# A change to a kernel

A Trainium2 kernel in raw Bass. Each change is traced through the code before it is run; then its result is given, and at the end why.

## The inputs

From the reference program:

~~~python
D_MODEL = 1024
BATCH = 1
SEQ = 256
DEPTH = 2
CHUNK = 64
Q_BLOCK = 128
HEAD_DIM = 64
EPS = 1e-6
ROPE_THETA = 500000.0
ROPE_DIMS = HEAD_DIM // 4
A_HEADS = 4
A_VDIM = 2 * HEAD_DIM
B_HEADS = 8
B_LEFT_CHUNKS = 8
B_BAND = (B_LEFT_CHUNKS + 1) * CHUNK
REL_CLIP = 128
C_HEADS = 8
BRANCH_WIDTH = 512
N_BRANCH = 3
PEER_HEADS = 8
N_KEYS = 128
N_EXPERTS = N_KEYS * N_KEYS
PEER_QDIM = 256
PEER_HALF = PEER_QDIM // 2
PEER_TOPK = 16
PEER_TOKEN_BLOCK = 128
A_QK_W = A_HEADS * 2 * HEAD_DIM
A_V_W = A_HEADS * A_VDIM
B_W = B_HEADS * HEAD_DIM
C_W = C_HEADS * HEAD_DIM
GATE_W = N_BRANCH * D_MODEL
SPLIT_SIZES = (A_QK_W, A_QK_W, A_V_W, B_W, B_W, B_W, C_W, C_W, C_W, GATE_W)
SPLIT_POINTS = tuple(int(v) for v in np.cumsum(SPLIT_SIZES)[:-1])
IN_COLS = sum(SPLIT_SIZES)
kernel_name = 'hybrid_diff_band_stickbreak_peer'
_drawn_inputs = setup_inputs
def setup_inputs(seed: int = 0) -> dict:
    key = jax.random.key(seed)
    ks = jax.random.split(key, 20)
    nrm = lambda k, shape, sc: jax.random.normal(k, shape, jnp.float32) * sc
    gain = lambda k, shape: 1.0 + 0.02 * jax.random.normal(k, shape, jnp.float32)
    return {
        'x': nrm(ks[0], (BATCH, SEQ, D_MODEL), 1.0),
        'norm1_g': gain(ks[1], (DEPTH, D_MODEL)),
        'w_in': nrm(ks[2], (DEPTH, D_MODEL, IN_COLS), D_MODEL ** -0.5),
        'a_qnorm_g': gain(ks[3], (DEPTH, HEAD_DIM)),
        'a_knorm_g': gain(ks[4], (DEPTH, HEAD_DIM)),
        'lam_q1': nrm(ks[5], (DEPTH, HEAD_DIM), 0.1),
        'lam_k1': nrm(ks[6], (DEPTH, HEAD_DIM), 0.1),
        'lam_q2': nrm(ks[7], (DEPTH, HEAD_DIM), 0.1),
        'lam_k2': nrm(ks[8], (DEPTH, HEAD_DIM), 0.1),
        'a_subln_g': gain(ks[9], (DEPTH, A_VDIM)),
        'b_qnorm_g': gain(ks[10], (DEPTH, HEAD_DIM)),
        'b_knorm_g': gain(ks[11], (DEPTH, HEAD_DIM)),
        'b_rel_bias': nrm(ks[12], (DEPTH, B_HEADS, 2 * REL_CLIP + 1), 0.1),
        'w_branch': nrm(ks[13], (DEPTH, N_BRANCH, BRANCH_WIDTH, D_MODEL), BRANCH_WIDTH ** -0.5),
        'w_out': nrm(ks[14], (DEPTH, D_MODEL, D_MODEL), D_MODEL ** -0.5),
        'norm2_g': gain(ks[15], (DEPTH, D_MODEL)),
        'peer_wq': nrm(ks[16], (DEPTH, D_MODEL, PEER_HEADS * PEER_QDIM), D_MODEL ** -0.5),
        'peer_subkeys': nrm(ks[17], (DEPTH, 2, PEER_HEADS, N_KEYS, PEER_HALF), PEER_HALF ** -0.5),
        'peer_u': nrm(ks[18], (DEPTH, N_EXPERTS, D_MODEL), D_MODEL ** -0.5),
        'peer_v': nrm(ks[19], (DEPTH, N_EXPERTS, D_MODEL), PEER_HEADS ** -0.5),
    }
def setup_inputs(seed=0):
    import zlib
    import numpy as np
    out = dict(_drawn_inputs(seed))
    spreads = {}
    factors = {'b_qnorm_g': 4.161, 'b_knorm_g': 4.197}
    for name, (base, spread) in spreads.items():
        noise = np.random.default_rng([zlib.crc32(name.encode()), seed]).standard_normal(out[name].shape)
        drawn = base * np.exp(spread * noise) if base else spread * noise
        out[name] = __import__('jax').numpy.asarray(drawn.astype(out[name].dtype))
    for name, factor in factors.items():
        out[name] = (out[name] * factor).astype(out[name].dtype)
    return out
~~~

## The kernel

This version passes the check below. Parts that the changes do not touch are left out, as marked.

~~~python
import math
from contextlib import ExitStack
import numpy as np
import concourse.bass as bass
from concourse import mybir
D, T, LAYERS = 1024, 256, 2
P = 128
TT = T // P
KC = D // P
HD = 64
A_HEADS, B_HEADS, C_HEADS = 4, 8, 8
PEER_HEADS, KEYS, TOPK = 8, 128, 16
REL = 128
SLOTS, SLOT = 4, 1024
N_QKV, N_GATE, N_BR, N_OUT, N_WQ = 36, 24, 12, 8, 16
N_STREAM = N_QKV + N_GATE + N_BR + N_OUT + N_WQ
PAIRS = KEYS // 2
EARLY = 20
FILL = PAIRS - EARLY
N_EARLY = 2 * EARLY
N_LAYER = N_STREAM + 4 * PAIRS
N_POOL = N_EARLY + 2 * FILL + SLOTS
# ... lines 23 to 31 stand in the diff
N_USED = 27 + 12 + 6 + 8
UP_ORDER = (2, 0, 1)
BLOCKS = (6, 7, 0, 1, 3, 4, 8, 2, 5)
STEP_SLOTS = (2, 1) * 8
STEP_FROM = [sum(STEP_SLOTS[:i]) for i in range(17)]
EPS = 1e-6
SCALE = HD ** -0.5
NEG = -1e30
C_N1, C_N2, C_SUB, C_LAMI, C_OML, C_COS, C_SIN = 0, 8, 16, 17, 18, 19, 35
# ... lines 41 to 49 left out
    def __init__(self, sem, per_layer, start=0):
        self.sem, self.per_layer, self.start = sem, per_layer, start
    def at(self, layer, n):
        return layer * self.per_layer + (self.start + n)
# ... lines 54 to 56 left out
    def one(self, ins):
        self.n += 1
def build(nc, x_in, stream, w_u, w_v, subk, params, bias_in, out):
# ... lines 60 to 67 left out
    with ctx:
# ... lines 69 to 81 left out
        gains = sb("gains", [P, LAYERS, 16])
# ... lines 83 to 105 left out
        ps = ctx.enter_context(nc.psum_tensor("ps", [P, 8, 512], F))
# ... lines 107 to 151 left out
        G = view(0, KEYS, T)
# ... lines 153 to 165 left out
        fill_mm = Signal(sem("fill_mm"), 2 * FILL)
        fill_gelu = Signal(sem("fill_gelu"), FILL)
        fill_used = Signal(sem("fill_used"), FILL, 2)
        kept_done = Signal(sem("kept_done"), GROUPS, 4)
# ... lines 170 to 176 left out
        x_ready = [Signal(sem(f"x_ready{n}"), 16) for n in range(4)]
# ... lines 178 to 184 left out
        normT_mm = Signal(sem("normT_mm"), 8)
# ... lines 186 to 189 left out
        qkv_ev = Signal(sem("qkv_ev"), 18)
# ... lines 191 to 206 left out
        score_mm = Signal(sem("score_mm"), 16)
        smax_ready = Signal(sem("smax_ready"), 16)
# ... lines 209 to 238 left out
        hot_ready = Signal(sem("hot_ready"), GROUPS)
        hot_weighted = Signal(sem("hot_weighted"), GROUPS)
        g_mm = Signal(sem("g_mm"), GROUPS, 4)
        g_ready = Signal(sem("g_ready"), GROUPS)
        low_copied = Signal(sem("low_copied"), GROUPS)
# ... lines 244 to 250 left out
        def used(n):
            if n < N_QKV:
                cb, k = n // 4, n % 4
                return (qkv_mm, 2 * cb + 2) if k == 3 else (w_used, 3 * cb + k + 1)
# ... lines 255 to 260 left out
            n -= N_BR
            if n < N_OUT:
                return (wout_mm, 2 * (n // 4) + 2) if n % 4 == 3 else (w_used, 39 + 3 * (n // 4) + n % 4 + 1)
            n -= N_OUT
            return (pq_mm, n // 2 + 1) if n % 2 else (w_used, 45 + n // 2 + 1)
        def x_tile(n):
            return x[:, n % 2, (n // 2) * 512:(n // 2 + 1) * 512]
        def h_tile(h, n):
            return h[:, 4 * (n // 2):4 * (n // 2) + 4, (n % 2) * P:(n % 2 + 1) * P]
        def by_head(i):
            return (i % 8) // 4, i % 4
        def fill_key(pair):
            return KEYS - N_EARLY - 2 * (pair + 1)
        def c_heads(c):
            if c < 2:
                return 1, c, [c + 2 * j for j in range(4)]
            par_, g = (c - 2) % 2, (c - 2) // 2
            return 0, par_, [par_ + 4 * g, par_ + 4 * g + 2]
        block = ctx.enter_context(nc.Block())
        @block.sync
        def _(sp):
            def load_x(n):
                sp.dma_start(x_tile(n), x_in[:, n % 2, (n // 2) * 512:(n // 2 + 1) * 512]).then_inc(x_ready[n].sem, 16)
# ... lines 284 to 287 left out
            for layer in range(LAYERS):
                def load_stream(r, k):
                    load(layer, r * SLOTS + (k + 1 - SLOTS), k,
                         stream[bass.ds(r * SLOTS + (layer * N_STREAM + k), 1), :, :].rearrange("a p n -> p (a n)"))
# ... lines 292 to 296 left out
                with sp.Fori(1, N_STREAM // SLOTS) as r:
# ... lines 298 to 304 left out
                for i in range(SLOTS):
                    load_u(KEYS - N_EARLY + i, N_STREAM + i + 1 - SLOTS, i)
                with sp.Fori(1, N_EARLY // SLOTS) as r:
                    for i in range(SLOTS):
                        load_u(r * SLOTS + (KEYS - N_EARLY + i), r * SLOTS + (i + 1 - SLOTS), i, early_ready)
                for n in range(2 * FILL):
# ... lines 311 to 315 left out
                with sp.Fori(2, N_EARLY // SLOTS) as r:
                    for i in range(SLOTS):
                        load_v(r * SLOTS + (KEYS - N_EARLY + i), r * SLOTS + (N_V + i + 1 - SLOTS), i)
                with sp.Fori(0, 2 * FILL // SLOTS) as r:
                    for i in range(SLOTS):
                        load_v(r * SLOTS + i, r * SLOTS + (N_V + N_EARLY + i + 1 - SLOTS), i)
            for n in range(4):
                sp.wait_ge(x_ready[n].sem, x_ready[n].at(LAYERS, 16))
                sp.dma_start(out[:, n % 2, (n // 2) * 512:(n // 2 + 1) * 512], x_tile(n)).then_inc(stored, 16)
            sp.wait_ge(stored, 64)
        @block.gpsimd
        def _(pool):
# ... lines 328 to 344 left out
            with pool.Fori(0, LAYERS) as layer:
                for n in range(4):
                    pool.wait_ge(x_ready[n].sem, x_ready[n].at(layer, 16))
# ... lines 348 to 375 left out
                with pool.Fori(0, N_POOL // SLOTS) as r:
                    for i in range(SLOTS):
                        pool.wait_ge(hi_ready.sem, hi_ready.at(layer, r * SLOTS + (N_STREAM + i + 1)))
# ... lines 379 to 385 left out
        def _(pe):
            mm = nc.tensor.matmul
            for s in (v_mm, g_mm):
                pe.sem_inc(s.sem, s.start)
            def product(out_, left, right, start, stop, group=False):
                mm(out_, left[0], right[0], start=start, stop=False, skip_group_check=group)
                mm(out_, left[0], right[1], start=False, stop=False, skip_group_check=group)
                return mm(out_, left[1], right[0], start=False, stop=stop, skip_group_check=group)
            pe.wait_ge(constants, 1)
            def transposes(dst, src, count):
# ... lines 396 to 406 stand in the diff
                    mm(ps[:, (7, 0)[which], 0:T], ones, diag[:].rearrange("p t q -> p (t q)"), start=True, stop=True
                       ).then_inc(spread_mm.sem, 1)
                def by_token(lhs, bank, n0, signal, first_wait, lhs_wait=lambda k, t: None, after=lambda k: None):
                    for k in range(4):
                        pe.wait_ge(w_ready.sem, w_ready.at(layer, n0 + k + 1))
                        for t in range(TT):
                            lhs_wait(k, t)
                            if k == 0:
# ... lines 415 to 422 left out
                        if k < 3:
                            last.then_inc(w_used.sem, 1)
                        after(k)
                def by_feature(bank, n0, signal, parts=(0, 1)):
                    for c2 in parts:
                        pe.wait_ge(w_ready.sem, w_ready.at(layer, n0 + c2 + 1))
                        for kc in range(KC):
                            last = product(ps[:, bank, c2 * T:(c2 + 1) * T],
# ... lines 431 to 437 stand in the diff
                def side_tile(n, ten, t):
                    bank = 4 + (n % 4 if n < 10 else n % 2)
                    if n == 3:
                        pe.wait_ge(spread_ready.sem, spread_ready.at(layer, 1))
                    if n >= 10:
                        pe.wait_ge(side_ev.sem, side_ev.at(layer, max(10, n - 1)))
                    transposes(ps[:, bank, :], tok[:, ten, t, :], 4).then_inc(side_mm.sem, 1)
                def c_transposes(ten):
                    for t in range(TT):
                        pe.wait_ge(qkv_ev.sem, qkv_ev.at(layer, 2 * (ten - 4) + t + 1))
# ... lines 448 to 452 left out
                def c_scores(c):
# ... lines 454 to 456 left out
                    for j, h in enumerate(heads):
                        rows = slice(64 * par_, 64 * par_ + 64)
                        last = mm(ps[:, 4 + c % 4, j * n:(j + 1) * n],
# ... lines 460 to 462 left out
                def c_later(c):
# ... lines 464 to 468 left out
                    last = mm(ps[:, 6 + c % 2, :], from_here, ce[:, c, :], start=True, stop=(kt == 1))
                    if kt == 0:
                        g = (c - 2) // 2
                        last = mm(ps[:, 6 + c % 2, :].rearrange("p (h q) -> p h q", h=2)[:, :, P:T], ones,
# ... lines 473 to 475 left out
                def c_out(o):
                    pe.wait_ge(a_ready.sem, a_ready.at(layer, 6))
                    pe.wait_ge(qkv_ev.sem, qkv_ev.at(layer, 14))
                    for h in range(4 * o, 4 * o + 4):
                        par_, rows = h % 2, slice(64 * (h % 2), 64 * (h % 2) + 64)
                        at = ((h // 2) % 2) * T
                        mm(ps[rows, 6 + o, at:at + T], vals[:, 2, 0, h * HD:(h + 1) * HD],
                           cz[:, 2 + par_ + 2 * (h // 4), ((h // 2) % 2) * T:((h // 2) % 2 + 1) * T],
                           start=True, stop=False)
                        last = mm(ps[rows, 6 + o, at + P:at + T], vals[:, 2, 1, h * HD:(h + 1) * HD],
                                  cz[:, par_, (h // 2) * P:(h // 2 + 1) * P], start=False, stop=True)
                    last.then_inc(cout_mm.sem, 1)
                def score(i):
                    t, ch = by_head(i)
# ... lines 490 to 504 stand in the diff
                    10: ((c_scores, 0), (c_scores, 1)), 11: ((c_scores, 2), (c_scores, 3)),
                    12: ((c_scores, 4),), 13: ((c_scores, 5),),
                    17: ((ab_transposes, 0),), 21: ((c_later, 0),), 22: ((c_later, 1), (ab_transposes, 1)),
                    23: ((c_later, 2),), 24: ((c_later, 3),),
                    25: ((c_later, 4), (ab_transposes, 2)), 26: ((c_later, 5),),
                    29: ((ab_transposes, 3),), 31: ((c_out, 0), (c_out, 1)),
                    32: ((first_score, 0),), 34: ((first_score, 1),),
                }
                for cb in range(9):
                    def bank_free(t):
                        if cb >= 2:
                            pe.wait_ge(qkv_ev.sem, qkv_ev.at(layer, 2 * cb + t - 3))
# ... lines 517 to 523 stand in the diff
                def gate_slot(n):
                    g, c2 = n // 2, n % 2
                    if g < 2:
                        pe.wait_ge(yc_ready.sem, yc_ready.at(layer, 2))
                    elif c2 == 0:
                        pe.wait_ge(gate_ev.sem, gate_ev.at(layer, g - 1))
                    by_feature(6 + g % 2, N_QKV + 2 * g, gate_mm, (c2,))
                def prob_transposes(i):
                    t, _ = by_head(i)
# ... lines 533 to 539 left out
                def mix(i):
                    t, ch = by_head(i)
                    pe.wait_ge(probT_ready.sem, probT_ready.at(layer, i + 1))
                    if i == 0:
                        pe.wait_ge(qkv_ev.sem, qkv_ev.at(layer, 18))
                    if i >= 8 and ch == 0:
                        pe.wait_ge(ya_normed.sem, ya_normed.at(layer, t + 1))
                    if i < 8:
                        for kt in range(t + 1):
                            last = mm(ps[:, t, ch * P:(ch + 1) * P], ptr[:, i % 2, kt * P:(kt + 1) * P],
                                      vals[:, 0, kt, ch * P:(ch + 1) * P], start=(kt == 0), stop=(kt == t))
                    else:
                        for c in range(2):
                            h = 2 * ch + c
                            for kt in range(t + 1):
                                at = (c * (t + 1) + kt) * P
                                last = mm(ps[64 * c:64 * c + 64, t, ch * P:(ch + 1) * P],
                                          vals[:, 1, kt, h * HD:(h + 1) * HD], ptr[:, i % 2, at:at + P],
# ... lines 558 to 567 stand in the diff
                    if i:
                        mix(i - 1)
                mix(15)
                for t in range(TT):
                    pe.wait_ge(ya_normed.sem, ya_normed.at(layer, t + 1))
                    pe.wait_ge(probT_ready.sem, probT_ready.at(layer, 15 + t))
                    transposes(ps[:, 4 + t, :], yan[:, t, :], 4).then_inc(yaT_mm.sem, 1)
                for u in range(12):
                    n = N_QKV + N_GATE + u
# ... lines 577 to 596 left out
                def between_outputs(k):
                    if k == 1:
                        norm_transposes(out_added, (0, 1))
                for c in range(2):
                    by_token((m_hi, m_lo), lambda t: 4 + 2 * c + t, N_STREAM - N_WQ - N_OUT + 4 * c, wout_mm,
                             lambda t: None,
                             merged_wait if c == 0 else lambda k, t: None, between_outputs if c else lambda k: None)
                norm_transposes(out_added, (2, 3))
                def first_query(tile, half):
                    n = N_STREAM - N_WQ + 2 * tile
# ... lines 607 to 619 left out
                for n in range(N_WQ // 2):
# ... lines 621 to 624 left out
                    by_feature(4 + n % 4, N_STREAM - N_WQ + 2 * n, pq_mm, (0, 1) if n >= 2 else (1,))
# ... lines 626 to 628 left out
                for n in range(8):
                    pe.wait_ge(pq_ready.sem, pq_ready.at(layer, 2 * n + 2 if n < 4 else 8))
                    for q in range(4):
                        ch = (n % 4) * 4 + q
                        last = mm(ps[:, n, q * P:(q + 1) * P], pqT[:, ch, (n // 4) * P:(n // 4 + 1) * P],
# ... lines 634 to 650 left out
                with pe.Fori(0, EARLY // 2 - 1) as r:
# ... lines 652 to 661 left out
                def gate_group(n, k):
                    pe.wait_ge(hot_weighted.sem, hot_weighted.at(layer, n + 1))
                    pe.wait_ge(kept_done.sem, kept_done.at(layer, n - 1))
                    for q in range(4):
                        last = mm(ps[:, 4 * k + q // 2, (q % 2) * T:(q % 2 + 1) * T], hot[k][:, q, 0, :],
# ... lines 667 to 676 left out
                    pe.wait_ge(fill_used.sem, fill_used.at(layer, u - 1))
                    for e in range(2):
                        fill_slot(u, k, e)
                        for at, n, hot_at in groups:
                            if at == e:
                                gate_group(n, hot_at)
                pe.wait_ge(early_gelu.sem, early_gelu.at(layer, EARLY - 1))
                fill_slot(0, 0, 0)
                fill_slot(0, 0, 1)
# ... lines 686 to 695 stand in the diff
                    for e in range(2):
                        pe.wait_ge(signal.sem, signal.at(layer, n + (e + 1)))
                        for t in range(TT):
                            for half in range(2):
                                last = product(ps[:, 4 + 2 * t + half, :],
                                               [w[:, k, e * T + t * P:e * T + (t + 1) * P] for w in (wgt_hi, wgt_lo)],
                                               [w[:, 2 * k + e, half * 512:(half + 1) * 512] for w in (w_hi, w_lo)],
                                               start=(first and e == 0), stop=False,
                                               group=True)
                    last.then_inc(v_mm.sem, 1)
                pe.wait_ge(kept_done.sem, kept_done.at(layer, GROUPS))
                for p in range(2):
                    expert_out(p, p, N_POOL - SLOTS + 2 * p, early_ready, first=(p == 0))
                with pe.Fori(1, PAIRS // 2 - 1) as it:
                    for k in range(2):
                        expert_out(it * 2 + k, k, it * SLOTS + (N_V + 2 * k))
                expert_out(PAIRS - 2, 0, N_DVE - 4)
                pe.wait_ge(wgt_ready.sem, wgt_ready.at(layer, PAIRS))
                pe.wait_ge(w_ready.sem, w_ready.at(layer, N_DVE))
                for n in range(4):
                    t, half = n % 2, n // 2
                    for e in range(2):
                        last = product(ps[:, 4 + 2 * t + half, :],
                                       [w[:, 1, e * T + t * P:e * T + (t + 1) * P] for w in (wgt_hi, wgt_lo)],
# ... lines 720 to 725 stand in the diff
            own = Count()
            for s in (hi_ready, early_gelu):
                act.sem_inc(s.sem, s.start)
            act.dma_start(gains[:], params[:, :, 0:16].rearrange("l p n -> p l n")).then_inc(gains_loaded, 16)
            act.wait_ge(constants, 1)
            with act.Fori(0, LAYERS) as layer:
                def load_small():
                    act.wait_ge(wgt_ready.sem, wgt_ready.at(layer, 0))
# ... lines 734 to 739 left out
                def split(n):
                    if n < SLOTS:
                        act.wait_ge(v_mm.sem, v_mm.at(layer, n // 2 - 1))
                    else:
                        sig, count = used(n - SLOTS)
                        act.wait_ge(sig.sem, sig.at(layer, count))
                    w = w_loaded[n % SLOTS]
                    act.wait_ge(w.sem, w.at(layer, 16 * (n // SLOTS + 1)))
                    f(w_hi[:, n % SLOTS, :], raw[:, n % SLOTS, :], ACT.Copy).then_inc(hi_ready.sem, 1)
                def square_sums(done):
                    for t in range(TT):
                        done(t)
                        f(nsq[:, t, :], x[:, t, :], ACT.Square, accum_out=ssq[:, t:t + 1]
                          ).then_inc(squared.sem, 1)
                def round_h(n):
                    f(h_tile(hT_hi, n), htmp[:, n, :].rearrange("p (a b) -> p a b", a=4), ACT.Copy
                      ).then_inc(hT_hi_ready.sem, 1)
                def round_tiles(which, tiles):
                    for n in tiles:
                        act.wait_ge(gained.sem, gained.at(layer, 4 * which + n + 1))
                        round_h(n)
# ... lines 761 to 770 stand in the diff
                def rows_ready(t):
                    for n in (t, t + 2):
                        act.wait_ge(x_ready[n].sem, x_ready[n].at(layer, 16))
                square_sums(rows_ready)
                act.wait_ge(lam_sum.sem, lam_sum.at(layer, 1))
                f(lam[:, 2:4], lam[:, 0:2], ACT.Exp).then_inc(lam_exp.sem, 1)
                normed = {0: 0, 1: 1, 3: 2, 4: 3}
                where = {0: tok[:, 0], 1: tok[:, 1], 2: vals[:, 0], 3: tok[:, 2], 4: tok[:, 3],
                         5: vals[:, 1], 6: tok[:, 4], 7: tok[:, 5], 8: vals[:, 2]}
                def take_block(cb):
                    block = BLOCKS[cb]
                    for t in range(TT):
                        bank = 2 * (cb % 2) + t
                        act.wait_ge(qkv_mm.sem, qkv_mm.at(layer, 2 * cb + t + 1))
                        if cb == 0:
# ... lines 786 to 789 left out
                        f(where[block][:, t, :], ps[:, bank, :], ACT.Copy, scale=rstd[:, t:t + 1]).then_inc(qkv_ev.sem, 1)
# ... lines 791 to 828 left out
                    13: ((take_c_scores, 4), (take_c_scores, 5)),
                    14: ((c_exponents, 0),), 15: ((c_exponents, 1),), 16: ((c_logs, 0),), 17: ((c_logs, 1),),
                    18: ((take_ab_transposes, 0),), 23: ((c_weights, 0), (take_ab_transposes, 1)),
                    24: ((c_weights, 1),), 25: ((c_weights, 2),), 26: ((c_weights, 3), (take_ab_transposes, 2)),
                    27: ((c_weights, 4),), 28: ((c_weights, 5),),
                    30: ((take_ab_transposes, 3),), 32: ((take_c_out, 0), (take_c_out, 1)),
                }
                for n in range(N_QKV):
# ... lines 837 to 843 stand in the diff
                    if n % 4 == 3:
                        take_block(n // 4)
                def after_gates(i):
                    for n in range(STEP_FROM[i], STEP_FROM[i + 1]):
                        split(N_QKV + n + SLOTS)
                def take_probT(i):
                    t, _ = by_head(i)
                    n = (1 if i < 8 else 2) * (t + 1) * P
# ... lines 852 to 859 left out
                def exponents_of(i):
                    t, _ = by_head(i)
                    act.wait_ge(smax_ready.sem, smax_ready.at(layer, i + 1))
# ... lines 863 to 890 left out
                for n in range(N_STREAM - N_WQ - N_OUT - N_BR, N_STREAM - N_WQ):
                    split(n + SLOTS)
                    if n == N_STREAM - N_WQ - 3:
                        round_tiles(1, (0, 1))
                round_tiles(1, (2, 3))
# ... lines 896 to 900 left out
                for n in range(N_WQ // 2):
                    if n < 6:
                        for k in range(2):
                            split(N_STREAM - N_WQ + 2 * n + k + SLOTS)
                    if n == 7:
                        for e in range(2):
                            split_e(e, N_STREAM // SLOTS, *used(N_STREAM - SLOTS + e))
# ... lines 908 to 922 left out
                def early_pair(q, k, rnd, first=False, between=()):
                    for e in range(2):
                        sig, count = used(N_STREAM - 2 + e) if first else (early_mm, q)
# ... lines 926 to 930 left out
                    f(G[:, at:at + 2, :] if first else G[:, bass.ds(q * 2 + at, 2), :],
                      ps[:, 2 + k, :].rearrange("p (a b) -> p a b", a=2), ACT.Gelu).then_inc(early_gelu.sem, 1)
                def early_pairs(q0, count):
                    with act.Fori(0, count // 2) as r:
                        for k in range(2):
                            early_pair(r * 2 + (q0 + k), 1 - k, r + (N_STREAM // SLOTS + (q0 + k + 1) // 2))
# ... lines 937 to 939 left out
                early_pair(0, 0, N_STREAM // SLOTS, first=True)
                early_pairs(1, EARLY - 4)
                early_pair(EARLY - 3, 1, N_STREAM // SLOTS + (EARLY - 2) // 2, between=range(TT))
                early_pair(EARLY - 2, 0, N_STREAM // SLOTS + (EARLY - 1) // 2)
                def fill_split(n, sig, count):
                    split_e(n % SLOTS, (N_STREAM + N_EARLY + n) // SLOTS, sig, count)
# ... lines 946 to 981 left out
                for u in range(FILL):
                    for e in range(2):
                        if e == 1:
                            take_hidden(u)
                        for at, n in groups_of(u):
                            if at == e:
                                copy_low(n)
                                if 2 <= n + 1 < GROUPS:
                                    weigh_hot(n + 1)
                        fill_split(2 * u + e + 4, fill_mm, 2 * u + e + 1)
                with act.Fori(1, PAIRS // 2) as it:
                    for k in range(2):
                        for e in range(2):
                            split_e(2 * k + e, it + (N_STREAM + N_EARLY + 2 * FILL) // SLOTS, v_mm, it * 2 + (k - 1))
# ... lines 996 to 999 left out
        def _(dve):
            v = nc.vector
            own = Count()
            for s in (wgt_ready, w_ready, fill_used, kept_done):
                dve.sem_inc(s.sem, s.start)
            dve.wait_ge(constants, 1)
            dve.wait_ge(gains_loaded, 16)
            dve.sem_inc(seen_dve, 1)
            for layer in range(LAYERS):
                def split(n, layer=layer):
                    for i in n:
# ... lines 1011 to 1017 stand in the diff
                        gain = gains[:, layer, at:at + 4]
# ... lines 1019 to 1025 stand in the diff
                                        h_tile(hT_hi, n).bitcast(F), ALU.subtract).then_inc(hT_ready.sem, 1)
                def make_diag(which):
                    dve.wait_ge(rstd_ready.sem, rstd_ready.at(layer, 2 * which + 2))
                    v.tensor_scalar(diag[:, 0, :], ident[:], rstd[:, 0:1], None, ALU.mult)
                    v.tensor_scalar(diag[:, 1, :], ident[:], rstd[:, 1:2], None, ALU.mult).then_inc(diag_ready.sem, 1)
                def scale_tiles():
                    dve.wait_ge(spread_ready.sem, spread_ready.at(layer, 2))
                    dve.sem_inc(seen_dve, 1)
                    for n in range(4):
                        t = n % 2
# ... lines 1036 to 1047 stand in the diff
                dve.wait_ge(par_loaded.sem, par_loaded.at(layer, 16))
                dve.sem_inc(seen_dve, 1)
                own.one(v.tensor_tensor(lam_w[:], par[:, C_LAM:C_LAM + 128].rearrange("p (a b) -> p a b", a=2),
                                        par[:, C_LAM + 128:C_LAM + 256].rearrange("p (a b) -> p a b", a=2),
                                        ALU.mult).then_inc(dve_chain, 1))
                dve.wait_ge(dve_chain, own.n)
                v.tensor_reduce(lam[:, 0:2], lam_w[:], AX.X, ALU.add).then_inc(lam_sum.sem, 1)
                dve.wait_ge(lam_exp.sem, lam_exp.at(layer, 1))
                own.one(v.tensor_tensor(lam[:, 4:5], lam[:, 2:3], lam[:, 3:4], ALU.subtract).then_inc(dve_chain, 1))
# ... lines 1057 to 1063 left out
                def head_norm(i):
# ... lines 1065 to 1067 left out
                    dve.wait_ge(qkv_ev.sem, qkv_ev.at(layer, 4 + i + 1))
                    last = v.tensor_tensor(z, z, qk_rs[:, i, :].unsqueeze(2).broadcast_to([P, 8, HD]), ALU.mult)
                    if ten < 2:
# ... lines 1071 to 1076 left out
                        pair = tok[:, ten, t, :].rearrange("p (h d) -> p h d", h=8)[:, :, 0:16].rearrange(
# ... lines 1078 to 1080 left out
                        for j, col in enumerate((C_COS, C_SIN)):
                            tab = par[:, col + 8 * t:col + 8 * t + 8]
                            own.one(v.tensor_tensor(rope_t[:, j, :, :].rearrange("p h (a d) -> p h a d", a=2), pair,
# ... lines 1084 to 1090 left out
                def c_sums(i):
# ... lines 1092 to 1099 left out
                def c_keep(i):
# ... lines 1101 to 1110 left out
                def c_take_later(c):
# ... lines 1112 to 1114 left out
                def c_mask(c):
                    dve.wait_ge(a_exp.sem, a_exp.at(layer, c + 1))
                    n = P if c < 2 else T
                    blocks = cz[:, c, :].rearrange("p (h q) -> p h q", q=n)[:, :, 0:P]
                    v.scalar_tensor_tensor(out=blocks, in0=blocks, scalar=1.0,
                                           in1=strict.unsqueeze(1).broadcast_to([P, 512 // n, P]),
                                           op0=ALU.min, op1=ALU.mult).then_inc(a_ready.sem, 1)
                def head_block(i):
                    head_sums(2 * i)
                    head_sums(2 * i + 1)
# ... lines 1125 to 1135 stand in the diff
                    dve.wait_ge(spread_ready.sem, spread_ready.at(layer, 1))
                    dve.wait_ge(gate_mm.sem, gate_mm.at(layer, g + 1))
                    v.tensor_tensor(gates[:, 2 * g:2 * g + 2, :], ps[:, 6 + g % 2, :].rearrange("p (a b) -> p a b", a=2),
                                    rstd_b[:].unsqueeze(1).broadcast_to([P, 2, T]), ALU.mult).then_inc(gate_ev.sem, 1)
                def after_gates(i):
                    for n in range(STEP_FROM[i], STEP_FROM[i + 1]):
                        if n % 2:
                            take_gate(n // 2)
                        split((N_QKV + n + SLOTS,))
                def score_max(i):
                    t, ch = by_head(i)
                    n, off = (t + 1) * P, (1 - t) * P
                    s = sring[:, i % 3, :, 0:n]
                    if i >= 3:
                        dve.wait_ge(probT_mm.sem, probT_mm.at(layer, i - 2))
# ... lines 1151 to 1157 stand in the diff
                def probabilities(i):
                    t, _ = by_head(i)
                    s = [sring[:, i % 3, c, 0:(t + 1) * P] for c in range(2)]
                    dve.wait_ge(exp_ready.sem, exp_ready.at(layer, i + 1))
                    own.one(v.reciprocal(rinv[:, i, :], rsum[:, i, :]).then_inc(dve_chain, 1))
                    dve.wait_ge(dve_chain, own.n)
                    if i < 8:
                        own.one(v.tensor_scalar(rinv[:, i, 1:2], rinv[:, i, 1:2], lam[:, 5:6], None, ALU.mult).then_inc(dve_chain, 1))
                        own.one(v.tensor_scalar(s[0], s[0], rinv[:, i, 0:1], None, ALU.mult).then_inc(dve_chain, 1))
# ... lines 1167 to 1183 left out
                def split_outputs(b, done):
                    dve.wait_ge(done.sem, done.at(layer, 2))
# ... lines 1186 to 1189 left out
                for n in range(N_QKV):
                    split((n + SLOTS,))
                    if n == 1:
                        make_diag(0)
                    for work, which in between.get(n, ()):
                        work(which)
# ... lines 1196 to 1222 left out
                for u in range(12):
                    split((N_STREAM - N_WQ - N_OUT - N_BR + u + SLOTS,))
# ... lines 1225 to 1238 left out
                        hi, lo = m_hi[:, d0:d0 + 2, :], m_lo[:, d0:d0 + 2, :]
                        dve.wait_ge(dve_chain, own.n)
                        own.one(v.tensor_copy(hi, part).then_inc(dve_chain, 1))
                        dve.wait_ge(dve_chain, own.n)
                        v.tensor_tensor(lo, part, hi.bitcast(F), ALU.subtract).then_inc(merged_ready.sem, 1)
                def add_out(n):
                    c, t = n // 2, n % 2
                    dve.wait_ge(wout_mm.sem, wout_mm.at(layer, n + 1))
# ... lines 1247 to 1256 stand in the diff
                add_out(2)
                add_out(3)
                gain_tiles(1, (2, 3))
                rest_tiles(4, (2, 3))
                split((N_STREAM - N_WQ - 1 + SLOTS,))
                for n in range(12):
                    split((N_STREAM - N_WQ + n + SLOTS,))
                    if n == 2:
# ... lines 1265 to 1267 left out
                rest_tiles(8, range(4))
# ... lines 1269 to 1375 left out
                def weigh_fill(u):
# ... lines 1377 to 1379 left out
                    pair = G[:, fill_key(u):fill_key(u) + 2, 0:built]
                    v.tensor_tensor(pair, pair, ps[:, 2 + u % 2, :].rearrange("p (a b) -> p a b", a=2)[:, :, 0:built],
# ... lines 1382 to 1403 left out
                                    wgt_hi[:, k, :].bitcast(F).rearrange("p (a b) -> p a b", a=2), ALU.subtract
                                    ).then_inc(wgt_ready.sem, 1)
                for u in range(FILL):
                    for _, n in groups_of(u):
                        add_kept(n)
                        add_late(n)
                        if n + 2 < GROUPS:
                            make_hot(n + 2)
# ... lines 1412 to 1418 stand in the diff
                            weigh(p, p, slice(KEYS - N_EARLY + 2 * p, KEYS - N_EARLY + 2 * p + 2))
                    weigh_fill(u)
                dve.wait_ge(fill_used.sem, fill_used.at(layer, FILL))
                dve.sem_inc(seen_dve, 1)
                with dve.Fori(1, EARLY // 2) as it:
                    for k in range(2):
                        weigh(it * 2 + k, k, bass.ds(it * 4 + (KEYS - N_EARLY + 2 * k), 2))
                        for e in range(2):
                            split_e(it * SLOTS + (N_V + 2 * k + e), 2 * k + e)
                with dve.Fori(0, FILL // 2) as it:
                    for k in range(2):
                        weigh(it * 2 + (EARLY + k), k, bass.ds(it * 4 + 2 * k, 2))
                        for e in range(2):
                            split_e(it * SLOTS + (N_V + N_EARLY + 2 * k + e), 2 * k + e)
                for n in range(4):
                    t, half = n % 2, n // 2
                    if n < 3:
                        dve.wait_ge(v_part.sem, v_part.at(layer, n + 1))
                    else:
# ... lines 1438 to 1445 stand in the diff
def kernel(x, norm1_g, w_in, a_qnorm_g, a_knorm_g, lam_q1, lam_k1, lam_q2, lam_k2, a_subln_g, b_qnorm_g,
           b_knorm_g, b_rel_bias, w_branch, w_out, norm2_g, peer_wq, peer_subkeys, peer_u, peer_v):
    import concourse.bacc as bacc
    from concourse.bass_utils import run_bass_kernel_spmd
    L = LAYERS
    f32 = np.float32
    def arr(a):
        return np.asarray(a)
# ... lines 1454 to 1465 left out
    ], axis=1).reshape(L * N_STREAM, P, SLOT)
# ... lines 1467 to 1503 left out
~~~

## The check

Each version is built for the chip and then run in the instruction-level simulator with its race detector on. The run must end, and the outputs must be finite and agree with the reference within bounds. A version can fail by a data race, a semaphore race, a deadlock, NaN or inf, wrong values, a read of memory that it has not written, or a refusal by the build. The simulator fills memory that was never written with NaN and refuses most reads of bytes that still belong to an earlier tile.

## Change 1, to the kernel above

~~~diff
--- before.py
+++ after.py
@@ -23,9 +23,11 @@
 N_DVE = N_LAYER - N_POOL
 N_V = N_STREAM - SLOTS
 GROUPS = T // 4
+EXTRA = 38
 def groups_of(pair):
-    first = 3 * (pair // 2) + pair % 2
-    return [(e, n) for e, n in (((0, first), (1, first + 1)) if pair % 2 else ((1, first),)) if n < GROUPS]
+    first = 3 * (pair // 2) + pair % 2 + (pair > EXTRA)
+    two = pair % 2 or pair == EXTRA
+    return [(e, n) for e, n in (((0, first), (1, first + 1)) if two else ((1, first),)) if n < GROUPS]
 PAIR_OF = {n: pair for pair in range(FILL) for _, n in groups_of(pair)}
 BUILT = [4 * sum(1 for n in PAIR_OF if PAIR_OF[n] <= pair) for pair in range(FILL)]
 ROUNDS = N_LAYER // SLOTS
@@ -396,11 +398,14 @@
                 for q in range(count):
                     last = nc.tensor.transpose(dst[:, q * P:(q + 1) * P], src[:, q * P:(q + 1) * P], ident[:])
                 return last
-            with pe.Fori(0, LAYERS) as layer:
-                def norm_transposes(done, tiles):
-                    for n in tiles:
-                        done(n)
-                        transposes(ps[:, n, :], x_tile(n), 4).then_inc(normT_mm.sem, 1)
+            def norm_transposes(done, tiles):
+                for n in tiles:
+                    done(n)
+                    transposes(ps[:, n, :], x_tile(n), 4).then_inc(normT_mm.sem, 1)
+            def x_there(n, layer=0):
+                pe.wait_ge(x_ready[n].sem, x_ready[n].at(layer, 16))
+            norm_transposes(x_there, (0, 1))
+            for layer in range(LAYERS):
                 def spread(which):
                     pe.wait_ge(masks_ready.sem, masks_ready.at(layer, 1))
                     pe.wait_ge(diag_ready.sem, diag_ready.at(layer, which + 1))
@@ -431,7 +436,7 @@
                                            [w[:, (n0 + c2) % SLOTS, kc * P:(kc + 1) * P] for w in (w_hi, w_lo)],
                                            [h[:, kc, :] for h in (hT_hi, hT_lo)], start=(kc == 0), stop=(kc == KC - 1))
                         last.then_inc((w_used if c2 == 0 else signal).sem, 1)
-                norm_transposes(lambda n: pe.wait_ge(x_ready[n].sem, x_ready[n].at(layer, 16)), range(4))
+                norm_transposes(lambda n: x_there(n, layer), (2,))
                 def h_wait(k, t):
                     if k % 2 == 0:
                         pe.wait_ge(hT_ready.sem, hT_ready.at(layer, k + t + 1))
@@ -490,15 +495,13 @@
                     q_, k_ = (0, 1) if i < 8 else (2, 3)
                     for c in range(2):
                         rows = slice(64 * c, 64 * c + 64)
-                        last = mm(ps[:, 2 + c, 0:(t + 1) * P],
+                        last = mm(ps[:, 2 + i % 2, c * T:c * T + (t + 1) * P],
                                   qkT[rows, q_, ch, t * P:(t + 1) * P], qkT[rows, k_, ch, 0:(t + 1) * P],
                                   start=True, stop=True)
                     last.then_inc(score_mm.sem, 1)
                 def first_score(i):
                     pe.wait_ge(side_ev.sem, side_ev.at(layer, 18))
-                    pe.wait_ge(qkv_ev.sem, qkv_ev.at(layer, 16))
-                    if i:
-                        pe.wait_ge(smax_ready.sem, smax_ready.at(layer, i))
+                    pe.wait_ge(qkv_ev.sem, qkv_ev.at(layer, 15 + i))
                     score(i)
                 between = {
                     5: ((c_transposes, 4),), 8: ((c_transposes, 5),),
@@ -517,7 +520,9 @@
                     def after_slot(k):
                         for work, which in between.get(4 * cb + k, ()):
                             work(which)
-                        if 4 * cb + k == 3:
+                        if 4 * cb + k == 0:
+                            norm_transposes(lambda n: x_there(n, layer), (3,))
+                        if 4 * cb + k == 5:
                             spread(0)
                     by_token((hT_hi, hT_lo), lambda t: 2 * (cb % 2) + t, 4 * cb, qkv_mm, bank_free,
                              h_wait if cb == 0 else lambda k, t: None, after_slot)
@@ -558,10 +563,10 @@
                                           start=(kt == 0), stop=(kt == t))
                     last.then_inc(mix_mm.sem, 1)
                 for i in range(16):
+                    if i + 2 < 16:
+                        pe.wait_ge(smax_ready.sem, smax_ready.at(layer, i + 1))
+                        score(i + 2)
                     gate_slot(STEP_FROM[i])
-                    if i + 2 < 16:
-                        pe.wait_ge(smax_ready.sem, smax_ready.at(layer, i + 2))
-                        score(i + 2)
                     prob_transposes(i)
                     for n in range(STEP_FROM[i] + 1, STEP_FROM[i + 1]):
                         gate_slot(n)
@@ -686,10 +691,10 @@
                 gate_group(0, 0)
                 pe.wait_ge(early_gelu.sem, early_gelu.at(layer, EARLY))
                 pe.sem_inc(seen_pe, 1)
-                with pe.Fori(0, (FILL - 4) // 4) as it:
+                with pe.Fori(0, (EXTRA - 2) // 4) as it:
                     for u in range(1, 5):
                         fill_pair(it * 4 + u, u % 2, [(e, it * 6 + n, n % 2) for e, n in groups_of(u)])
-                for u in range(FILL - 3, FILL):
+                for u in range(EXTRA - 1, FILL):
                     fill_pair(u, u % 2, [(e, n, n % 2) for e, n in groups_of(u)])
                 def expert_out(p, k, n, signal=w_ready, first=False):
                     pe.wait_ge(wgt_ready.sem, wgt_ready.at(layer, p + 1))
@@ -720,6 +725,8 @@
                                        [w[:, 2 + e, half * 512:(half + 1) * 512] for w in (w_hi, w_lo)],
                                        start=False, stop=(e == 1), group=True)
                     last.then_inc((v_part if n < 3 else v_mm).sem, 1)
+                    if n in (1, 2) and layer + 1 < LAYERS:
+                        norm_transposes(lambda n: x_there(n, layer + 1), (n - 1,))
         @block.scalar
         def _(act):
             f = nc.scalar.activation
@@ -761,10 +768,10 @@
                 def take_spread(which):
                     act.wait_ge(spread_mm.sem, spread_mm.at(layer, which + 1))
                     f(rstd_b[:], ps[:, (7, 0)[which], 0:T], ACT.Copy).then_inc(spread_ready.sem, 1)
+                split(0)
+                round_tiles(0, (0, 1))
+                split(1)
                 load_small()
-                split(0)
-                split(1)
-                round_tiles(0, (0, 1))
                 split(2)
                 round_tiles(0, (2, 3))
                 split(3)
@@ -837,7 +844,7 @@
                     split(n + SLOTS)
                     if n == 0:
                         load_bias()
-                    if n == 4:
+                    if n == 6:
                         take_spread(0)
                     for work, which in between.get(n, ()):
                         work(which)
@@ -1011,7 +1018,7 @@
                         dve.wait_ge(hi_ready.sem, hi_ready.at(layer, i + 1))
                         v.tensor_tensor(w_lo[:, i % SLOTS, :], raw[:, i % SLOTS, :],
                                         w_hi[:, i % SLOTS, :].bitcast(F), ALU.subtract).then_inc(w_ready.sem, 1)
-                def gain_tiles(which, tiles):
+                def gain_tiles(which, tiles, layer=layer):
                     for n in tiles:
                         dve.wait_ge(normT_mm.sem, normT_mm.at(layer, 4 * which + n + 1))
                         at = (C_N1, C_N2)[which] + 4 * (n // 2)
@@ -1019,7 +1026,7 @@
                         v.tensor_tensor(htmp[:, n, :].rearrange("p (a b) -> p a b", a=4),
                                         ps[:, n, :].rearrange("p (a b) -> p a b", a=4),
                                         gain.unsqueeze(2).broadcast_to([P, 4, P]), ALU.mult).then_inc(gained.sem, 1)
-                def rest_tiles(at, tiles):
+                def rest_tiles(at, tiles, layer=layer):
                     for n in tiles:
                         dve.wait_ge(hT_hi_ready.sem, hT_hi_ready.at(layer, at + n + 1))
                         v.tensor_tensor(h_tile(hT_lo, n), htmp[:, n, :].rearrange("p (a b) -> p a b", a=4),
@@ -1036,12 +1043,13 @@
                         tile = htmp[:, n, :].rearrange("p (a b) -> p a b", a=4)
                         v.tensor_tensor(tile, tile, rstd_b[:, t * P:(t + 1) * P].unsqueeze(1).broadcast_to([P, 4, P]),
                                         ALU.mult).then_inc(renormed.sem, 1)
-                gain_tiles(0, (0, 1))
                 if layer == 0:
+                    gain_tiles(0, (0, 1))
                     split((0,))
-                rest_tiles(0, (0, 1))
+                    rest_tiles(0, (0, 1))
+                gain_tiles(0, (2,))
                 split((1,))
-                gain_tiles(0, (2, 3))
+                gain_tiles(0, (3,))
                 split((2,))
                 rest_tiles(0, (2, 3))
                 split((3,))
@@ -1125,11 +1133,11 @@
                 between = {
                     12: ((head_block, 0),), 13: ((head_norm, 0),), 14: ((head_norm, 1),),
                     16: ((head_block, 1),), 17: ((c_sums, 0),), 18: ((c_keep, 0), (head_norm, 2)),
-                    19: ((c_sums, 1), (head_norm, 3)), 20: ((c_keep, 1), (head_block, 2)),
-                    22: ((c_take_later, 0), (head_norm, 4)), 23: ((c_take_later, 1), (head_norm, 5)),
-                    24: ((c_take_later, 2), (head_block, 3)), 25: ((c_take_later, 3), (c_mask, 0)),
-                    26: ((c_take_later, 4), (head_norm, 6), (c_mask, 1)),
-                    27: ((c_take_later, 5), (head_norm, 7), (c_mask, 2)),
+                    19: ((c_sums, 1), (head_norm, 3)), 20: ((c_keep, 1), (c_take_later, 0)),
+                    21: ((c_take_later, 1), (head_block, 2)), 22: ((c_take_later, 2), (head_norm, 4)),
+                    23: ((head_norm, 5),), 24: ((c_take_later, 3), (head_block, 3)),
+                    25: ((c_take_later, 4), (c_mask, 0)), 26: ((c_take_later, 5), (head_norm, 6), (c_mask, 1)),
+                    27: ((head_norm, 7), (c_mask, 2)),
                     28: ((c_mask, 3),), 29: ((c_mask, 4),), 30: ((c_mask, 5),),
                 }
                 def take_gate(g):
@@ -1151,7 +1159,8 @@
                     dve.wait_ge(score_mm.sem, score_mm.at(layer, i + 1))
                     add = (blockmask[:, off:off + n].unsqueeze(1).broadcast_to([P, 2, n]) if i < 8
                            else bias[:, 2 * ch:2 * ch + 2, off:off + n])
-                    own.one(v.scalar_tensor_tensor(out=s, in0=ps[:, 2:4, 0:n],
+                    own.one(v.scalar_tensor_tensor(out=s,
+                                                     in0=ps[:, 2 + i % 2, :].rearrange("p (a b) -> p a b", a=2)[:, :, 0:n],
                                                      scalar=SCALE, in1=add, op0=ALU.mult, op1=ALU.add).then_inc(dve_chain, 1))
                     dve.wait_ge(dve_chain, own.n)
                     v.tensor_reduce(nmax[:, i, :], s, AX.X, ALU.max, negate=True).then_inc(smax_ready.sem, 1)
@@ -1247,10 +1256,10 @@
                     v.tensor_tensor(x[:, t, c * 512:(c + 1) * 512], x[:, t, c * 512:(c + 1) * 512],
                                     ps[:, 4 + n, :], ALU.add).then_inc(x_mid.sem, 1)
                 for n in range(N_OUT - 1):
-                    split((N_STREAM - N_WQ - N_OUT + n + SLOTS,))
                     if n == 4:
                         add_out(0)
                         add_out(1)
+                    split((N_STREAM - N_WQ - N_OUT + n + SLOTS,))
                     if n == 5:
                         gain_tiles(1, (0, 1))
                         rest_tiles(4, (0, 1))
@@ -1412,7 +1421,7 @@
                         keep(n)
                         if n + 2 < GROUPS:
                             make_rest(n + 2)
-                    if u == FILL - 1:
+                    if u == FILL - 2:
                         dve.wait_ge(kept_done.sem, kept_done.at(layer, GROUPS))
                         dve.sem_inc(seen_dve, 1)
                         for p in range(2):
@@ -1438,8 +1447,16 @@
                         dve.wait_ge(v_mm.sem, v_mm.at(layer, PAIRS))
                     v.tensor_tensor(x_tile(n), x_tile(n), ps[:, 4 + 2 * t + half, :], ALU.add
                                     ).then_inc(x_ready[n].sem, 16)
-                    if n == 1 and layer + 1 < LAYERS:
-                        split((0,), layer + 1)
+                    if layer + 1 < LAYERS:
+                        if n == 0:
+                            split((0,), layer + 1)
+                        if n == 1:
+                            gain_tiles(0, (0,), layer + 1)
+                        if n == 2:
+                            rest_tiles(0, (0,), layer + 1)
+                            gain_tiles(0, (1,), layer + 1)
+                        if n == 3:
+                            rest_tiles(0, (1,), layer + 1)
                 dve.wait_ge(dve_chain, own.n)
                 dve.sem_clear(dve_chain)
                 own.n = 0
~~~

### Trace

1. Hunks in order.
- `EXTRA = 38`, `groups_of`: pair 38 takes two groups, later pairs shift by one.
- PE: the layer loop is unrolled in Python. Tiles 0 and 1 of layer 0 are transposed before it, into banks 0 and 1.
- PE: tile 2 goes at the layer start, tile 3 after slot 0, and `spread(0)` after slot 5.
- `score`: both halves c go to bank 2 + i%2, at columns c*256. `first_score` and step waits change, and the score precedes the gate slot.
- Fill: the hardware loop covers pairs 1 to 36, and 37 to 43 are unrolled.
- PE tail: tiles 0 and 1 of the next layer are transposed after final parts 1 and 2.
- ACT: order at the layer start; `take_spread(0)` at n = 6.
- DVE: `gain_tiles`/`rest_tiles` take a layer, next-layer work sits in the final adds, `c_take_later` moves earlier, `score_max` reads one bank, `add_out(0)` and `add_out(1)` precede a split, and early weighing moves to u = 42.

2. Group numbering. FILL = 44, GROUPS = 64. Pair 0 gives 0; pair 1 gives 1, 2; pair 2 gives 3; pair 36 gives 54; pair 37 gives 55, 56. Pair 38 has first = 57 and gives 57, 58. Pair 39 has 57+1+1 = 59 and gives 59, 60. Pair 40 gives 61, and pair 41 gives 62, 63. Pair 42 starts at 64 and is empty. No number is missing or doubled.

3. PE fill loop. (38-2)//4 = 9 trips. Trip 0 covers pairs 1 to 4, groups 1 to 6. Trip 4 covers pairs 17 to 20, groups 25 to 30. Trip 8 covers pairs 33 to 36, with `it * 6 + n` reaching 48+6 = 54. The parity of n%2 survives because 6 is even. The unrolled range starts at 37. The sequence agrees with ACT and DVE, which unroll over `groups_of(u)`.

4. Can DVE at u = 42 wait on `kept_done` 64 for ever? Group 63 belongs to pair 41, whose work DVE issues before u = 42. `weigh(p, p, ...)` then sees complete gates. The middle of `weigh` is left out, but `expert_out` waits for `wgt_ready` p+1 and for `kept_done` 64 before banks 4 to 7 are overwritten.

5. Layer 0 start. PE writes banks 0 and 1 after `x_ready`, then bank 2, then needs `w_ready` 1 and `hT_ready` 1, 2 for slot 0. DVE supplies these through gain 0, 1, split 0 and rest 0, 1. ACT does `split(0)` then `round_tiles(0, (0, 1))`, so no cycle arises. DVE `gain_tiles(0, (3,))` needs `normT_mm` 4, which comes after slot 0. Slot 2 waits for `hT_ready` 3 and 4; slot 1 needs only chunks of tiles 0 and 1. Bank 3 is read by gain 3 before block cb = 1 reaches it.

6. `spread(0)` into bank 7. After slot 5 the side tiles 0 and 1 use banks 4 and 5; tile 3 waits for `spread_ready`, and comes after slot 8. ACT takes the spread at n = 6, after `split(10)`, which needs PE slot 6, issued after the spread. Bank 7's old reader is the x add of tile 3, covered by `x_ready[3]`, which PE awaits before transposing tile 3.

7. Layer tail. Is there a cycle between DVE and PE? After part 0, DVE adds tile 0 and raises `x_ready[0]` to 32 = at(1, 16). Its `split((0,), 1)` needs ACT `split(0)`, which waits for `v_mm` at(1, -1), the 63rd increment of layer 0; `expert_out(62)` gives it. After part 1, PE waits for `x_ready[0]` and transposes into bank 0, whose group readers ended under `kept_done` 64. DVE `gain_tiles(0, (0,), 1)` follows. PE issues part 2, then awaits `x_ready[1]`, signalled by DVE before that gain. DVE then needs `hT_hi_ready` 1, which ACT gives after `split(0)`. Tile 1 follows the same way, and part 3 needs nothing new. No cycle. The `htmp` allocation is left out, so an alias with a buffer still read cannot be settled.

8. May ACT overwrite `hT_hi` while PE still reads it? ACT passes `v_mm` 63 in `split(0)` before rounding, and PE's expert hidden products precede that increment. Matmuls complete in order, so the reads are over. `gains` is loaded once for both layers, so the early gain reads need no new parameter load.

9. DVE at n = 20 now waits for `c_later(0)`, issued by PE after slot 21. Slot 21 needs `w_ready` 22, given at DVE n = 17. `c_later(3)` needs `c_keep(1)`, which stands before `c_take_later(0)` at 20. `c_take_later(2)` at 22 needs PE slot 23, whose split was at n = 19; (3) at 24 needs slot 24, split at n = 20; (5) at 26 needs slot 26, split at 22. Head norms 4 and 5 precede `ab_transposes(2)`. It closes with the printed lines.

10. Score bank reuse over time. Score 0 in bank 2 needs block cb = 7, t = 0 evacuated: `qkv_ev` 15. Score 1 in bank 3 needs 16; `15 + i` gives both. At step 0, score 2 returns to bank 2 after `smax_ready` 1, which follows the DVE read of score 0. At step 7, score 9 waits for 8, and at step 13, score 15 waits for 14. The DVE operand `[:, :, 0:n]` reads columns 0:n and 256:256+n, matching `c * T`. With t = 0 only 128 columns of each half are read, all written. Values and cross-engine order close.

11. What happens inside one score? For c = 0 the operands are `qkT[0:64, ...]`, for c = 1 `qkT[64:128, ...]`. These are row tiles (0, 0) and (64, 0), each with K = 64. Both outputs are 128 partitions wide. Before, c chose bank 2 or bank 3. Now for i = 0 both are in bank 2: columns 0:128 and 256:384, in the same four quadrants. The two matmuls are consecutive in `for c in range(2)` with no wait between.

12. Does PE order protect this? The Trainium skill's TensorE page lets different row tiles run concurrently, starting about 4 ns apart, with completion in order. Completion order does not separate the writes in time. Its PSUM page says two row tiles must not access one bank together, and that such writes into one bank and quadrant raise the collision error or silently spoil sums. Disjoint columns do not help. For i = 4 (t = 1) the streams are 256 columns each, so the overlap is long. All 16 scores of both layers have it.

13. Is there another mixed bank for comparison? `c_scores` holds one `par_` per c, so each bank gets one row tile at a time; `c_out` and the B part of `mix` contract over 128 rows and split output columns. Nothing printed separates the new pair. Overlapping starts of different banks, as before, were harmless.

14. The `add_out` move waits for `wout_mm` 1 and 2, whose four weight slots are already split, so that closes.

15. Weighing. Ordering and deadlock questions close on printed lines, apart from the unseen aliasing of `htmp`. The one fault found is the unordered pair of row-tile writes into one PSUM bank, first met at `score(0)`. Whether the simulator's detector models row-tile concurrency is uncertain, and without it the version would finish with right values. The forecast is a PSUM bank conflict.

Verdict before the run: it fails with a data race (chance of passing: 48 in 100).

### Result

The version failed with a data race.

~~~text
PsumBankConflict: PSUM bank conflict (core 0): PE WRITE(ps) and the earlier PE WRITE(ps) both use PSUM bank 2, partitions 0-31, and nothing orders them: the earlier instruction is PE instruction #504 and engine PE is only synchronized with PE instructions through #475. PSUM collision: two Tensor Engine matmuls from different row tiles (stationary operands at SBUF partitions 0 and 64, tiling mode 64x128) write the same PSUM bank quadrant (partitions 0-127 and 0-127) without ordering. The PE array runs different row tiles of one tiling mode concurrently; on trn2 this is NRT error 1004 (PSUM_COLLISION) at 4 or more fp32 columns per matmul and silently wrong sums at 1-2 columns.
Prior Instruction I-1914 :  PE Matmult wait:S[qkv_ev]>=15 out=[dt.float32@ps_set+1024:[[4096, 128], [1, 128]]] in=[dt.float32@arena_set+10240:[[32768, 64], [1, 128]], dt.float32@arena_set+9216:[[32768, 64], [1, 128]]] start_tensor_calc=True stop_tensor_calc=True tile_size=(64, 128) tile_position=(0, 0) 
Current Instruction I-1915 :  PE Matmult out=[dt.float32@ps_set+1280:[[4096, 128], [1, 128]]] in=[dt.float32@arena_set+2107392:[[32768, 64], [1, 128]], dt.float32@arena_set+2106368:[[32768, 64], [1, 128]]] start_tensor_calc=True stop_tensor_calc=True tile_size=(64, 128) tile_position=(64, 0)  update:S[score_mm]++1
~~~

## Trying a fix

Steps 11 and 12 found it. I-1914 is c = 0 of `score(0)`, row tile (0, 0); I-1915 is c = 1, row tile (64, 0). Both write bank 2, offsets 1024 and 1280 being columns 0 and 256, and #475 precedes PE instruction #504.

~~~diff
--- before.py
+++ after.py
@@ -208,4 +208,5 @@
         yc_ready = Signal(sem("yc_ready"), 2)
         score_mm = Signal(sem("score_mm"), 16)
+        score_half = Signal(sem("score_half"), 16)
         smax_ready = Signal(sem("smax_ready"), 16)
         exp_ready = Signal(sem("exp_ready"), 16)
@@ -496,4 +497,7 @@
                     for c in range(2):
                         rows = slice(64 * c, 64 * c + 64)
+                        if c:
+                            last.then_inc(score_half.sem, 1)
+                            pe.wait_ge(score_half.sem, score_half.at(layer, i + 1))
                         last = mm(ps[:, 2 + i % 2, c * T:c * T + (t + 1) * P],
                                   qkT[rows, q_, ch, t * P:(t + 1) * P], qkT[rows, k_, ch, 0:(t + 1) * P],
~~~

The c = 0 matmul raises `score_half` on completion and c = 1 waits for count i + 1, 16 per layer, so the two writes are ordered while the banks still alternate by i. `score_mm` keeps its counts. The increment precedes its wait, so no deadlock follows. One semaphore more should fit, likely. The run stopped in layer 0, so the tail's early transposes, the unseen `htmp` placement and the fill may still hide a second fault. Chance of passing: 77 in 100.

The patched version passed the check.

The run confirms that the `score_half` wait orders the two halves of each score, and it shows no second fault that the check finds in the tail, the fill or `htmp`; the patched version was not run on a chip. The patch cures the fault and keeps the alternation by `i % 2`. It gives up the overlap of the two row tiles in a score. A bank for each `c`, as before the change, would also separate them, but would give up that alternation.

## Why change 1 failed

The Trainium skill's PSUM and TensorE pages give the rule: different row tiles of one tiling mode run concurrently, so their writes into one PSUM bank and quadrant need ordering, and disjoint columns do not count as order. Before the change `ps[:, 2 + c, 0:(t + 1) * P]` gave each row tile its own bank.

A chip would be harmed: the PSUM page gives the collision error at 4 or more fp32 columns per matmul, and these have at least 128.

The trace in hindsight. Steps 11 and 12 decided it, and the verdict named the right failure. Step 13 compares the other matmuls that share a bank.

The recount confirms the groups of pairs 38 to 41, the nine fill trips, the 63 `v_mm` increments before `split(0)` of layer 1, and the score waits of step 10.

The result settles step 15's doubt whether the detector models row-tile concurrency. Step 7 left the `htmp` aliasing open. The first run stopped too early to speak to it, but the patched version keeps those tail lines and passed the simulator. Step 6's side-tile positions and step 9's `c_later` waits rest partly on left-out lines. No second fault was named.

To carry over. When a change packs outputs of several matmuls into one PSUM bank, compare the start partitions of their SBUF operands. Different row tiles of one tiling mode need separate banks or quadrants, or a wait or an explicit drain between them, even when their columns are disjoint and they share the TensorE queue.
